# A change to a kernel

A Trainium2 kernel in raw Bass. Each change is traced through the code before it is run; then its result is given, and at the end why.

## The inputs

From the reference program:

~~~python
D_MODEL = 1024
BATCH = 1
SEQ = 512
DEPTH = 1
N_MEM = 256
POOL_WIDTH = D_MODEL
POOL_WINDOWS = (2, 4, 8, 16)
POOL_GROUPS = len(POOL_WINDOWS)
POOL_GROUP_DIM = POOL_WIDTH // POOL_GROUPS
LRU_WIDTH = D_MODEL
LRU_HEADS = 8
LRU_HEAD_DIM = LRU_WIDTH // LRU_HEADS
LRU_CONV = 4
LRU_C = 8.0
SCONV_WIDTH = D_MODEL
SCONV_K = 3
N_BRANCH = 3
SPLIT_POINTS = (POOL_WIDTH,
                POOL_WIDTH + LRU_WIDTH,
                POOL_WIDTH + LRU_WIDTH + SCONV_WIDTH,
                POOL_WIDTH + LRU_WIDTH + 2 * SCONV_WIDTH,
                POOL_WIDTH + LRU_WIDTH + 3 * SCONV_WIDTH)
IN_COLS = POOL_WIDTH + LRU_WIDTH + 3 * SCONV_WIDTH + N_BRANCH * D_MODEL
X_HEADS = 4
X_HEAD_DIM = D_MODEL // X_HEADS
D_FF = -(-8 * D_MODEL // (3 * 256)) * 256
ALPHA = (2 * DEPTH) ** 0.25
BETA = (8 * DEPTH) ** -0.25
LN_EPS = 1e-5
kernel_name = "hybrid_pool_rglru_shortconv_deepnorm"
~~~

The reference program's inputs, by name, type and shape:

~~~text
x: float32 [1, 512, 1024]
mem: float32 [1, 256, 1024]
w_in: float32 [1, 1024, 8192]
b_in: float32 [1, 8192]
pool_w: float32 [1, 4, 256, 256]
pool_scale: float32 [1, 1024]
lru_conv_w: float32 [1, 4, 1024]
lru_conv_b: float32 [1, 1024]
lru_w_r: float32 [1, 8, 128, 128]
lru_b_r: float32 [1, 1024]
lru_w_i: float32 [1, 8, 128, 128]
lru_b_i: float32 [1, 1024]
lru_lambda: float32 [1, 1024]
lru_w_out: float32 [1, 1024, 1024]
sconv_w: float32 [1, 3, 1024]
sconv_w_out: float32 [1, 1024, 1024]
w_mix_out: float32 [1, 1024, 1024]
xa_w_q: float32 [1, 1024, 1024]
xa_w_k: float32 [1, 1024, 1024]
xa_w_v: float32 [1, 1024, 1024]
xa_w_o: float32 [1, 1024, 1024]
ffn_w_gate: float32 [1, 1024, 2816]
ffn_w_up: float32 [1, 1024, 2816]
ffn_w_down: float32 [1, 2816, 1024]
ln_g: float32 [1, 3, 1024]
ln_b: float32 [1, 3, 1024]
~~~

## The kernel

This version passes the check below. Parts that the changes do not touch are left out, as marked.

~~~python
from contextlib import ExitStack
import concourse.bass as bass
from concourse import mybir
ALU = mybir.AluOpType
ACT = mybir.ActivationFunctionType
AX = mybir.AxisListType
F32 = mybir.dt.float32
F32R = mybir.dt.float32r
P = 128
SPLIT_SLOTS = 4
RAW_SLOTS = 2
LOOKAHEAD = SPLIT_SLOTS - 1
# ... lines 13 to 21 left out
    def __init__(self, sem, credit=0):
        self.sem, self.credit = sem, credit
    def done(self, n):
        return n + (1 + self.credit)
def hybrid_layer(nc, x, mem, w_in, b_in, pool_w, pool_scale, lru_conv_w, lru_conv_b, lru_w_r, lru_b_r,
# ... lines 27 to 33 left out
    KT = D // P
# ... lines 35 to 40 left out
    GROUPS = len(POOL_WINDOWS)
# ... lines 42 to 45 left out
    A_ITERS = GROUPS
    B_SET, B_SETS, B_OUTS = 7, 6, 16
    B_STEPS = 1 + B_SET * B_SETS + B_OUTS - 1
    F_FIRST, F_SET, F_SETS = 4, 7, (HT - 2) // 2
    F_STEPS = F_FIRST + F_SET * F_SETS
    HEAD_STEPS = 6
    A0 = 0
    B0 = A0 + A_BODY * A_ITERS
# ... lines 54 to 63 left out
    with ExitStack() as ctx:
# ... lines 65 to 128 left out
            gates = sb("gates", [P, 2, KT, SEQ], F32, scope)
# ... lines 130 to 196 left out
        iv_done = signal("iv_done", 2)
        weights_used = signal("weights_used", SPLIT_SLOTS)
# ... lines 199 to 215 left out
        i_full = signal("i_full", 2)
# ... lines 217 to 220 left out
        gate_full = signal("gate_full")
        bt_hi = signal("bt_hi")
        b_chain = signal("b_chain")
# ... lines 224 to 236 left out
        w_lo = signal("w_lo", SPLIT_SLOTS)
# ... lines 238 to 248 left out
        lru_step = signal("lru_step", 1)
        sconv_step = signal("sconv_step", 6)
        out_step = signal("out_step", 4)
        bt_sum = signal("bt_sum")
        bt_lo = signal("bt_lo")
        bs_sum = signal("bs_sum")
        bc_sum = signal("bc_sum")
        g0_used = signal("g0_used")
        br_lo = signal("br_lo")
        out_mul = signal("out_mul")
# ... lines 259 to 274 left out
        CONV, POOL, LRU, SCONV, LN = 3, 3, 6, 3, 4
        def cols(w, first):
            return w[0].rearrange("(k p) n -> p k n", p=P)[:, :, bass.ds(first, COLS)]
        def k_rows(w, first):
            return w[0].rearrange("(k p) n -> p k n", p=P)[:, bass.ds(first, 2), :]
        LOADS = {"A": (0, 0, 3, 2), "C": (12, 8, 0, 0), "D": (14, 10, 0, 0),
                 "E": (20, 16, 0, 0), "F": (22, 18, 0, 0), "G": (23, 19, 1, 1)}
        FIRST = {"A": A0, "B": B0, "C": C0, "D": D0, "E": E0, "F": F0, "G": G0}
        BODY = {"A": A_BODY, "B": 0, "C": 0, "D": 0, "E": 0, "F": 0, "G": G_BODY}
        def wait_raw(eng, phase, it, unit):
# ... lines 285 to 287 left out
            n = unit // 2 if not (phase == "A" and unit > S_UNIT) else (unit - unit % 2) // 2 - unit % 2
            before, each = LOADS[phase][unit % 2], LOADS[phase][2 + unit % 2]
            eng.wait_ge(raw_in[unit % 2], 16 * (it * each + (before + n + 1)))
        def step_no(phase, it, s):
            return it * BODY[phase] + (FIRST[phase] + s)
        def is_small(phase, s):
            return phase == "A" and s % A_BODY // 2 == S_UNIT
# ... lines 295 to 302 left out
        TF1, TF2, TF4, TF3 = range(4)
        BT1, BT2 = (ta[:, 0], ta[:, 1]), (ta[:, 2], ta[:, 3])
        BT3, BT4 = (tb[:, 0], tb[:, 1]), (tb[:, 3], tb[:, 2])
# ... lines 306 to 334 left out
        def out_step_no(c):
            return 1 + B_SET * (B_SETS - 1) + 4 if c == 0 else B_SET * B_SETS + c
# ... lines 337 to 340 left out
        def bs_at(s, n):
            return bs_sum.done(4 * s + (1, 3, 2, 4).index(n))
        def bc_at(s, name):
            return bc_sum.done(3 * s + ("C11", "C22", "C12").index(name))
        def gate_at(s, name):
            return gate_full.done(8 * s + 2 * ("C11", "C21", "C22", "C12").index(name) + 1)
        def gate_c(s, row, tok):
# ... lines 348 to 360 stand in the diff
        T2, T1, T3, T4 = (xa[:, 6], xa[:, 7]), (xb[:, 0], xb[:, 1]), (xb[:, 2], xb[:, 3]), (xc[:, 0], xc[:, 1])
        def blocked(ap):
            return ap.rearrange("p (k n) -> p k n", k=4)
        def a11(s):
            return quarter(0)
        def a12(s):
            return quarter(1) if s % 2 == 0 else blocked(gb[:, 1, :])
# ... lines 368 to 388 left out
        def c_at(s, name):
            order = ("C11", "C22", "C12") if s < F_SETS - 1 else ("C22", "C11", "C12")
            return c_sum.done(3 * s + order.index(name))
        def silu_at(s, name):
            return silu_full.done(2 + 4 * (s // 2) + ("C11", "C22", "C21", "C12").index(name))
# ... lines 394 to 423 left out
        def _(sp):
            def load(phase, it, unit, *copies, sem=None):
                sp.wait_ge(w_lo.sem, w_lo.done(step_no(phase, it, 2 * unit - 3)))
# ... lines 427 to 442 left out
            load("A", 0, 1, (col_slot(1), cols(w_in, 0)))
            def rest_of_a(i, c0):
                load("A", i, 2, (col_slot(2), cols(w_in, c0 + 3 * D)))
                load_small(i)
                load("A", i, 4, (col_slot(4), cols(w_in, c0 + 4 * D)))
                load("A", i, 5, (col_slot(5), cols(w_in, c0 + 2 * D)))
            def load_small(i):
                small = slot(3)
                load("A", i, S_UNIT,
# ... lines 452 to 458 left out
            with sp.Fori(0, A_ITERS - 1) as i:
                rest_of_a(i, i * COLS)
                load("A", i, A_BODY // 2, (col_slot(0), cols(w_in, i * COLS + (D + COLS))))
                load("A", i, A_BODY // 2 + 1, (col_slot(1), cols(w_in, i * 2 * P + COLS)))
            rest_of_a(A_ITERS - 1, (A_ITERS - 1) * COLS)
# ... lines 464 to 470 left out
            sp.wait_ge(w_lo.sem, w_lo.done(A0 + A_BODY * A_ITERS - 4))
            gate_load(b11(0), 0, 0, 0, b11_in(0)[0])
            sp.wait_ge(w_lo.sem, w_lo.done(A0 + A_BODY * A_ITERS - 2))
            gate_load(b21(0), 0, 1, 0, b21_in(0)[0])
            sp.wait_ge(weights_used.sem, weights_used.done(A0 + A_BODY * A_ITERS - 5))
            gate_load(b22(0), 0, 1, 1, b22_in(0)[0])
            sp.wait_ge(w_lo.sem, w_lo.done(A0 + A_BODY * A_ITERS - 1))
            gate_load(b12(0), 0, 0, 1, b12_in(0)[0])
            for s in range(1, B_SETS):
                sp.wait_ge(w_lo.sem, w_lo.done(B0 + b_step(s - 1, "P5")))
# ... lines 481 to 484 left out
                else:
                    sp.wait_ge(w_lo.sem, w_lo.done(B0 + b_step(s - 2, "P4")))
                gate_load(b22(s), s, 1, 1, b22_in(s)[0])
                sp.wait_ge(w_lo.sem, w_lo.done(B0 + b_step(s - 1, "P7")))
                gate_load(b21(s), s, 1, 0, b21_in(s)[0])
                sp.wait_ge(w_lo.sem, w_lo.done(B0 + b_step(s - 1, "P3")))
                gate_load(b12(s), s, 0, 1, b12_in(s)[0])
            sp.wait_ge(bs_sum.sem, bs_at(B_SETS - 1, 2))
            out_load(0)
            sp.wait_ge(w_lo.sem, w_lo.done(B0 + b_step(B_SETS - 1, "P7")))
            out_load(1)
            sp.wait_ge(bs_sum.sem, bs_at(B_SETS - 1, 4))
            out_load(2)
            sp.wait_ge(w_lo.sem, w_lo.done(B0 + b_step(B_SETS - 1, "P3")))
            out_load(3)
            for n in range(4, B_OUTS):
                before = [m for m in range(n) if out_quarter(m) == out_quarter(n)][-1]
                sp.wait_ge(w_lo.sem, w_lo.done(B0 + out_step_no(before)))
# ... lines 503 to 516 left out
            sp.wait_ge(w_lo.sem, w_lo.done(F0 + 1))
            block_load(a11(0), 0, 0, 0, a11_in(0)[0])
            sp.wait_ge(w_lo.sem, w_lo.done(F0 + 3))
# ... lines 520 to 528 left out
            for s in range(2, F_SETS):
                sp.wait_ge(s_sum.sem, s_at(s - 2, 4))
                sp.wait_ge(w_lo.sem, w_lo.done(F0 + f_step(s - 2, "P2")))
                block_load(a12(s), s, 0, 1, a12_in(s)[0])
                sp.wait_ge(w_lo.sem, w_lo.done(F0 + f_step(s - 2, "P4")))
                block_load(a22(s), s, 1, 1, a22_in(s)[0])
                sp.wait_ge(s_sum.sem, s_at(s - 1, 3))
                sp.wait_ge(w_lo.sem, w_lo.done(F0 + f_step(s - 1, "P1")))
# ... lines 537 to 539 left out
            sp.wait_ge(w_lo.sem, w_lo.done(F0 + f_step(F_SETS - 2, "P4")))
            sp.wait_ge(s_sum.sem, s_at(F_SETS - 1, 3))
            sp.wait_ge(w_lo.sem, w_lo.done(F0 + f_step(F_SETS - 1, "P1")))
# ... lines 543 to 555 left out
        def _(pool):
# ... lines 557 to 559 left out
                                    pattern=[[-1, P]], channel_multiplier=1).then_inc(consts.sem, 1)
            nc.gpsimd.iota(tok1[:], pattern=[[1, POOL_PAD]], base=1, channel_multiplier=0,
                           allow_small_or_imprecise_dtypes=True).then_inc(consts.sem, 1)
            for dst, src in param_rows()[3:]:
                pool.dma_start(dst, src).then_inc(rows_in, 16)
            def split(phase, s):
                n, slot = FIRST[phase] + s, ring(phase, s)
                pool.wait_ge(w_hi.sem, w_hi.done(n))
# ... lines 568 to 574 stand in the diff
                    j = i * 2 + l
                    pool.wait_ge(conv_step.sem, conv_step.done(j * CONV + 2))
                    pool.wait_ge(i_full.sem, i_full.done(j))
                    nc.gpsimd.tensor_tensor(ig[l], ig[l], v[:, l, :], ALU.mult).then_inc(iv_done.sem, 1)
            pool.wait_ge(bc_sum.sem, bc_at(B_SETS - 1, "C12"))
            pool.dma_start(mem_nat[:], mem[0].rearrange("(t p) d -> p t d", p=P)).then_inc(mem_in, 16)
            pool.wait_ge(weights_used.sem, weights_used.done(C0 - 1))
# ... lines 582 to 594 left out
            pool.wait_ge(w_lo.sem, w_lo.done(F0 + f_step(F_SETS - 1, "P4")))
            load_gb(2)
        @block.tensor
        def _(pe):
# ... lines 599 to 602 left out
            def weights_ready(phase, it, s):
                pe.wait_ge(w_lo.sem, w_lo.done(step_no(phase, it, s)))
            def col_unit(phase, it, unit, bank, mh, ml, width=SEQ, first=None):
                for half in range(2):
# ... lines 607 to 609 left out
                    for l in range(2):
# ... lines 611 to 615 left out
                        if first and half == 1 and l == 0:
                            last.then_inc(first.sem, 1)
# ... lines 618 to 655 left out
            def a_pass(i, first=False):
                j1 = i * 2 + 1
                if first:
                    pe.wait_ge(xt_lo.sem, xt_lo.done(3))
                    half_tokens("A", 0, 0, 0, {(0, 0): lambda: turn_x(TT - 1)})
# ... lines 661 to 666 left out
                    half_tokens("A", 0, 0, 1, {})
                else:
                    pe.wait_ge(i_full.sem, i_full.done(i * 2 - 2))
                    col_unit("A", i, 0, 0, xT_h, xT_l)
                pe.wait_ge(i_full.sem, i_full.done(i * 2 - 1))
                col_unit("A", i, 1, 2, xT_h, xT_l)
                pe.wait_ge(sconv_step.sem, sconv_step.done(i * (2 * SCONV) - SCONV))
                col_unit("A", i, 2, 4, xT_h, xT_l)
                weights_ready("A", i, 6)
                pe.wait_ge(p_lo.sem, p_lo.done(j1))
                pe.wait_ge(par_done.sem, par_done.done(0))
                pe.wait_ge(out_step.sem, out_step.done(i * 2 - 1))
# ... lines 679 to 684 left out
                weights_ready("A", i, 7)
# ... lines 686 to 694 left out
                col_unit("A", i, 4, 4, xT_h, xT_l)
                pe.wait_ge(ypool.sem, ypool.done(j1))
                col_unit("A", i, 5, 6, xT_h, xT_l)
            a_pass(0, first=True)
            with pe.Fori(1, A_ITERS) as i:
                a_pass(i)
            def product(phase, n, bank, x_part_, fresh):
                weights_ready(phase, 0, n)
                h_, l_ = (w[:, ring(phase, n), :].rearrange("p (k n) -> p k n", k=4) for w in (wh, wl))
                mh, ml = x_part_
                for l in range(2):
                    for k in range(4):
                        last = mm3(ps[:, bank, l * 256:(l + 1) * 256],
                                   h_[:, k, l * P:(l + 1) * P], l_[:, k, l * P:(l + 1) * P],
# ... lines 709 to 731 stand in the diff
                for l in range(2):
                    for k in range(4):
                        last = mm3(ps[:, out_banks(u)[l], :],
                                   h_[:, k, l * P:(l + 1) * P], l_[:, k, l * P:(l + 1) * P],
                                   mh[:, 4 * half + k, :], ml[:, 4 * half + k, :],
                                   half == 0 and k == 0, half == 1 and k == 3)
                last.then_inc(weights_used.sem, 1)
            pe.wait_ge(i_full.sem, i_full.done(KT - 1))
            gate_1(0)
            for s in range(B_SETS):
                if s == 0:
                    pe.wait_ge(bt_lo.sem, bt_lo.done(0))
                elif s == 1:
                    pe.wait_ge(sconv_step.sem, sconv_step.done(SCONV * (KT - 1)))
                else:
                    pe.wait_ge(bc_sum.sem, bc_at(s - 2, "C12"))
                product("B", b_step(s, "P5"), bd_bank(s), BT1, True)
                pe.wait_ge(b_chain.sem, b_chain.done(3 * s))
                if s == 0:
                    pe.wait_ge(bt_lo.sem, bt_lo.done(1))
                product("B", b_step(s, "P6"), ba_bank(s), BT2, False)
                if s >= 2:
                    pe.wait_ge(bc_sum.sem, bc_at(s - 2, "C11"))
                product("B", b_step(s, "P2"), bb_bank(s), x_part(1, 0), True)
                pe.wait_ge(b_chain.sem, b_chain.done(3 * s + 1))
                if s == 0:
                    pe.wait_ge(bt_lo.sem, bt_lo.done(2))
                product("B", b_step(s, "P7"), ba_bank(s), BT3, False)
                if s < B_SETS - 1:
# ... lines 761 to 764 left out
                if s == 0:
                    pe.wait_ge(bt_lo.sem, bt_lo.done(3))
                product("B", b_step(s, "P4"), ba_bank(s), BT4, False)
                pe.wait_ge(bc_sum.sem, bc_at(s, "C22"))
# ... lines 769 to 772 left out
            pe.wait_ge(out_mul.sem, out_mul.done(11))
# ... lines 774 to 817 left out
            for k in range(4):
                k_ready("C", 0, k, k)
                for t in range(TT):
                    if k == 0 and t == 0:
                        pe.wait_ge(out_mul.sem, out_mul.done(13))
                    if k == 0 and t == 1:
                        pe.wait_ge(out_mul.sem, out_mul.done(15))
# ... lines 825 to 844 left out
            for h in range(HEADS):
                if h == 0:
                    pe.wait_ge(xt_lo.sem, xt_lo.done(12 + 1))
                elif h > 1:
# ... lines 849 to 876 left out
                col_unit("D", 0, 3 * h + 2, 4, xT_h, xT_l, first=q_first)
# ... lines 878 to 935 left out
            def product_1(s):
                if s >= 2:
                    if s % 2 == 0:
                        pe.wait_ge(silu_full.sem, silu_at(s - 2, "C21"))
# ... lines 940 to 942 left out
            def product_2(s):
                if s >= 2:
                    pe.wait_ge(c_sum.sem, c_at(s - 2, "C11"))
                elif s == 1:
# ... lines 947 to 950 left out
            for s in range(F_SETS):
                final = s == F_SETS - 1
                if not final:
# ... lines 954 to 960 left out
                if s >= 2:
                    pe.wait_ge(c_sum.sem, c_at(s - 2, "C12"))
# ... lines 963 to 967 left out
                if final:
# ... lines 969 to 975 left out
                pe.wait_ge(c_sum.sem, c_at(s, "C22"))
                product("F", f_step(s, "P3"), d_bank(s), x_blocks[1, 1], False)
            for k in range(G_BODY):
                k_ready("G", 0, k, 2 * KT + k)
                for t in (2, 0, 3, 1):
                    if k == 0 and t == 0:
                        pe.wait_ge(c_sum.sem, c_at(F_SETS - 2, "C12"))
                        pe.wait_ge(silu_full.sem, silu_at(F_SETS - 2, "C21"))
# ... lines 984 to 997 left out
        def _(act):
            def split(phase, it, s):
                s += LOOKAHEAD
                act.wait_ge(weights_used.sem, weights_used.done(step_no(phase, it, s - SPLIT_SLOTS)))
                if is_small(phase, s):
                    act.wait_ge(small_in, 48 * (it + 1))
                elif s % 2 == 0:
                    wait_raw(act, phase, it, s // 2)
                src, size = raw_part(phase, s)
                nc.scalar.activation(wh[:, ring(phase, s), 0:size], src, ACT.Copy).then_inc(w_hi.sem, 1)
            def turned(first, t, bank, dst, width):
                for half in range(2):
                    act.wait_ge(xt_full.sem, xt_full.done(first + half))
# ... lines 1011 to 1037 left out
                                     ACT.Square, bias=neg_mean[:, t:t + 1],
                                     accum_out=squares[:, t:t + 1]).then_inc(squares_done.sem, 1)
                act.wait_ge(squares_done.sem, squares_done.done(tile))
                nc.scalar.activation(dev[:, t:t + 1], squares[:, t:t + 1], ACT.Sqrt, scale=1.0 / D,
                                     bias=eps[:]).then_inc(dev_full.sem, 1)
            for s in (p_hi, i_full):
                act.sem_inc(s.sem, s.credit)
            for dst, src in param_rows()[:3]:
# ... lines 1046 to 1052 stand in the diff
                    wait_raw(act, "A", 0, 0)
                    nc.scalar.activation(wh[:, 1, :], raw[:, 0, 1024:2048], ACT.Copy).then_inc(w_hi.sem, 1)
            split("A", 0, -1)
            act.wait_ge(soft_step.sem, soft_step.done(1))
            nc.scalar.activation(soft[:, 2, :], soft[:, 1, :], ACT.Exp).then_inc(soft_exp.sem, 1)
            def gate_chains(i):
                act.wait_ge(weights_used.sem, weights_used.done(step_no("A", i, 7)))
                act.wait_ge(lru_step.sem, lru_step.done(i * (2 * LRU) - 1))
# ... lines 1061 to 1073 left out
                for l in range(2):
                    act.wait_ge(lru_step.sem, lru_step.done(i * (2 * LRU) + l))
                    nc.scalar.activation(sq[l], sq[l], ACT.Sqrt).then_inc(sq_full.sem, 1)
            split("A", 0, 0)
# ... lines 1078 to 1083 left out
            def gate_high(s, product):
# ... lines 1085 to 1087 left out
                elif product == "P2":
                    w_high("B", n, b12(s), b12_in(s))
                elif product == "P4":
                    w_high("B", n, b22(s), b22_in(s))
                elif product == "P5":
                    w_high("B", n, bs1(s), (bs_sum.sem, bs_at(s, 1)))
                elif product == "P6":
                    w_high("B", n, b11(s), (bs_sum.sem, bs_at(s, 2)))
                elif product == "P7":
                    w_high("B", n, b21(s), (bs_sum.sem, bs_at(s, 3)))
                else:
                    w_high("B", n, b12(s), (bs_sum.sem, bs_at(s, 4)))
            def out_high(c):
                w_high("B", out_step_no(c), quarter(out_quarter(c)), out_in(c))
            def bt_high(n, dst, src):
                act.wait_ge(bt_sum.sem, bt_sum.done((2, 4, 7, 9)[n]))
                nc.scalar.activation(dst[0], tf[:, src], ACT.Copy).then_inc(bt_hi.sem, 1)
            def a_pass(i, last=False):
# ... lines 1106 to 1117 stand in the diff
                        l = s - 2
                        j = i * 2 + l
                        if l == 0:
                            act.wait_ge(cur_set.sem, cur_set.done(i))
                        act.wait_ge(weights_used.sem, weights_used.done(step_no("A", i, 1)))
                        act.wait_ge(conv_step.sem, conv_step.done(j * CONV - 1))
                        nc.scalar.activation(zl[:, LRU_TAPS - 1:], ps[:, l, :], ACT.Identity,
                                             bias=cur[:, B_LRU, l:l + 1]).then_inc(zl_full.sem, 1)
                        act.wait_ge(zl_full.sem, zl_full.done(j))
                        act.wait_ge(iv_done.sem, iv_done.done(j - 2))
# ... lines 1128 to 1134 left out
                    if s == 4:
                        act.wait_ge(weights_used.sem, weights_used.done(step_no("A", i, 3)))
# ... lines 1137 to 1145 left out
                    if s in (6, 7):
                        l = s - 6
                        j = i * 2 + l
                        act.wait_ge(weights_used.sem, weights_used.done(step_no("A", i, 5)))
# ... lines 1150 to 1154 left out
                    if s in (10, 11):
# ... lines 1156 to 1158 left out
                        act.wait_ge(out_step.sem, out_step.done(j - 2))
                        nc.scalar.activation(o[:, l, :], ch[:, 0:SEQ], ACT.Identity,
                                             scale=cur[:, SC_W0, l:l + 1]).then_inc(o_tap0.sem, 1)
                if not last:
                    split("A", i, A_BODY)
            with act.Fori(0, A_ITERS - 1) as i:
                a_pass(i)
            a_pass(A_ITERS - 1, last=True)
# ... lines 1167 to 1169 left out
            def gate_sigmoid(s, row, tok, src):
                for l in range(2):
                    tile = 4 * (s % 2) + 2 * row + l
                    nc.scalar.activation(gate_c(s, row, tok)[:, l, :], src[:, l, :], ACT.Sigmoid,
                                         bias=par[:, B_GATE0 + s // 2, tile:tile + 1]).then_inc(gate_full.sem, 1)
            def gate_of(s, name, row, tok):
                act.wait_ge(bc_sum.sem, bc_at(s, name))
                gate_sigmoid(s, row, tok, gate_c(s, row, tok))
            def gate_21(s):
                act.wait_ge(weights_used.sem, b_used(s, "P4"))
# ... lines 1180 to 1196 stand in the diff
                final, nxt = s == B_SETS - 1, s + 1
                if final:
                    out_high(0)
                else:
                    gate_high(nxt, "P1")
                if s:
                    gate_of(s - 1, "C12", 0, 1)
                else:
                    act.wait_ge(bt_lo.sem, bt_lo.done(2))
                    bt_high(3, BT4, TF4)
                if s:
                    act.wait_ge(bc_sum.sem, bc_at(s - 1, "C12"))
                keep_b(s, "P6", bq)
                if final:
# ... lines 1211 to 1214 left out
                if s:
                    act.wait_ge(bc_sum.sem, bc_at(s - 1, "C22"))
                keep_b(s, "P7", br)
                if final:
# ... lines 1219 to 1222 left out
                else:
                    gate_high(nxt, "P5")
                    act.wait_ge(bc_sum.sem, bc_at(s, "C11"))
                    keep_b(nxt, "P1", bp1)
                    gate_high(nxt, "P6")
                gate_of(s, "C11", 0, 0)
                if final:
                    out_high(3)
                else:
                    gate_high(nxt, "P2")
                gate_21(s)
                gate_of(s, "C22", 1, 1)
                if final:
                    out_high(4)
                else:
                    gate_high(nxt, "P7")
            gate_of(B_SETS - 1, "C12", 0, 1)
# ... lines 1240 to 1346 left out
            def next_high(s, product):
                if product == "P1":
                    w_high("F", f_step(s, "P1"), a11(s), a11_in(s))
                elif product == "P2":
                    w_high("F", f_step(s, "P2"), a12(s), a12_in(s))
                elif product == "P4":
                    w_high("F", f_step(s, "P4"), a22(s), a22_in(s))
                elif product == "P6":
                    w_high("F", f_step(s, "P6"), blocked(s2[:]), sum_ready(s, 2))
                elif product == "P5":
                    w_high("F", f_step(s, "P5"), blocked(s1[:]), sum_ready(s, 1))
                elif product == "P7":
# ... lines 1359 to 1364 left out
            def keep_q(s):
                if s:
                    act.wait_ge(c_sum.sem, c_at(s - 1, "C12"))
                keep_chain(s, "P6", q_sum, a_bank(s))
            def keep_r(s):
                if s:
                    act.wait_ge(c_sum.sem, c_at(s - 1, "C22"))
                keep_chain(s, "P7", r_sum, a_bank(s))
            for s in range(F_SETS - 1):
                gate, nxt = s % 2 == 0, s + 1
                near_end = nxt == F_SETS - 1
                next_high(nxt, "P1")
                if not gate:
                    silu_of(s - 1, "C12", 0, 1)
                keep_q(s)
                next_high(s, "P4")
                if gate:
                    silu_of(s, "C11", 0, 0)
                next_high(s, "P3")
                keep_r(s)
                next_high(nxt, "P6" if near_end else "P2")
                act.wait_ge(c_sum.sem, c_at(s, "C11"))
                keep_chain(nxt, "P1", p1, a_bank(nxt))
                next_high(nxt, "P5" if near_end else "P6")
                if gate:
                    silu_of(s, "C22", 1, 1)
# ... lines 1391 to 1397 left out
                next_high(nxt, "P7" if near_end else "P5")
                next_high(nxt, "P2" if near_end else "P7")
            final = F_SETS - 1
            silu_of(final - 1, "C12", 0, 1)
            keep_q(final)
            next_high(final, "P4")
            next_high(final, "P3")
            keep_r(final)
            split("G", 0, -3)
            act.wait_ge(h_full.sem, h_full.done(HT - 5))
            act.wait_ge(w_lo.sem, w_lo.done(F0 + f_step(final, "P3")))
# ... lines 1409 to 1425 left out
        def _(dve):
            def split(phase, it, s):
                s += LOOKAHEAD
                dve.wait_ge(w_hi.sem, w_hi.done(step_no(phase, it, s)))
                src, size = raw_part(phase, s)
                slot = ring(phase, s)
                nc.vector.tensor_tensor(wl[:, slot, 0:size], src, wh[:, slot, 0:size].bitcast(F32),
                                        ALU.subtract).then_inc(w_lo.sem, 1)
            def turned(first, t, bank, dst_h, dst):
                for half in range(2):
                    part = (slice(None), slice(4 * half, 4 * half + 4), slice(t * P, (t + 1) * P))
                    dve.wait_ge(xt_hi.sem, xt_hi.done(first + half))
# ... lines 1438 to 1483 left out
            for s in (w_lo, conv_step, pool_step, p_lo, lru_step, sconv_step, out_step):
                dve.sem_inc(s.sem, s.credit)
            nc.vector.memset(eps[:], LN_EPS).then_inc(pads.sem, 1)
            for g, window in enumerate(POOL_WINDOWS):
                nc.vector.memset(inv_win[:, g:g + 1], 1.0 / window).then_inc(pads.sem, 1)
            dve.wait_ge(consts.sem, consts.done(1))
            nc.vector.reciprocal(tok1[:], tok1[:]).then_inc(corr_step.sem, 1)
            dve.wait_ge(corr_step.sem, corr_step.done(0))
            for g, window in enumerate(POOL_WINDOWS):
                nc.vector.tensor_scalar(corr[:, g, :], tok1[:], float(window), 1.0, ALU.mult,
# ... lines 1494 to 1501 stand in the diff
            nc.vector.tensor_copy(par[:, 0:DECAY, :].rearrange("p r k -> p (r k)"),
                                  ps[:, 7, 0:DECAY * KT]).then_inc(par_done.sem, 1)
            dve.wait_ge(par_done.sem, par_done.done(0))
            n_soft = [0]
            def soft_op(ins):
                ins.then_inc(soft_step.sem, 1)
                dve.wait_ge(soft_step.sem, soft_step.done(n_soft[0]))
# ... lines 1509 to 1558 left out
                nc.vector.scalar_tensor_tensor(out=ws[l], in0=ws[l], scalar=inv_win[:, bass.ds(i, 1)],
                                               in1=u[l][:, POOL_PAD:], op0=ALU.mult,
                                               op1=ALU.subtract).then_inc(pool_step.sem, 1)
            def pool_low(i, l):
                dve.wait_ge(p_hi.sem, p_hi.done(i * 2 + l))
                nc.vector.tensor_tensor(p_l[:, l, :], ws[l], p_h[:, l, :].bitcast(F32),
                                        ALU.subtract).then_inc(p_lo.sem, 1)
            def lru_clamp(i):
# ... lines 1567 to 1591 stand in the diff
                j = i * 2 + l
                dve.wait_ge(weights_used.sem, weights_used.done(step_no("A", i, 9)))
                dve.wait_ge(c_full.sem, c_full.done(j))
                dve.wait_ge(sconv_step.sem, sconv_step.done(j * SCONV - 1))
                nc.vector.scalar_tensor_tensor(out=ch[:, SCONV_TAPS - 1:], in0=ps[:, 4 + l, :],
                                               scalar=cur[:, B_H, l:l + 1], in1=c[:, l, :], op0=ALU.add,
                                               op1=ALU.mult).then_inc(sconv_step.sem, 1)
                dve.wait_ge(o_tap0.sem, o_tap0.done(j))
# ... lines 1600 to 1605 left out
            def conv_out(i, l):
                j = i * 2 + l
                if l == 0:
                    dve.wait_ge(weights_used.sem, weights_used.done(step_no("A", i, 11)))
                dve.wait_ge(sconv_step.sem, sconv_step.done(j * SCONV + 2))
                nc.vector.scalar_tensor_tensor(out=cnv_f[:, bass.ds(j, 1), :].rearrange("p k s -> p (k s)"),
                                               in0=ps[:, 6 + l, :], scalar=cur[:, B_B, l:l + 1],
                                               in1=o[:, l, :], op0=ALU.add, op1=ALU.mult).then_inc(out_step.sem, 1)
            def w_low(phase, n, src):
                slot = ring(phase, n)
                dve.wait_ge(w_hi.sem, w_hi.done(FIRST[phase] + n))
                nc.vector.tensor_tensor(wl[:, slot, :].rearrange("p (k n) -> p k n", k=4), src,
                                        wh[:, slot, :].rearrange("p (k n) -> p k n", k=4).bitcast(F32),
                                        ALU.subtract).then_inc(w_lo.sem, 1)
# ... lines 1620 to 1624 left out
            def gate_sum_1(s):
                if s:
                    dve.wait_ge(bs_sum.sem, bs_at(s - 1, 4))
                    dve.wait_ge(w_lo.sem, w_lo.done(B0 + b_step(s - 1, "P6")))
# ... lines 1629 to 1631 left out
            def gate_sum_3(s):
                dve.wait_ge(bs_sum.sem, bs_at(s, 1))
                dve.wait_ge(*b11_in(s))
                nc.vector.tensor_tensor(b21(s), b11(s), b21(s), ALU.subtract).then_inc(bs_sum.sem, 1)
            def gate_sum_2(s):
                dve.wait_ge(bs_sum.sem, bs_at(s, 3))
                dve.wait_ge(w_lo.sem, w_lo.done(B0 + b_step(s, "P1")))
                nc.vector.tensor_tensor(b11(s), bs1(s), b11(s), ALU.subtract).then_inc(bs_sum.sem, 1)
            def gate_sum_4(s):
                dve.wait_ge(bs_sum.sem, bs_at(s, 2))
                dve.wait_ge(w_lo.sem, w_lo.done(B0 + b_step(s, "P2")))
# ... lines 1643 to 1649 left out
            def bt_1():
                h11, l11, h12, l12 = (b.bitcast(F32) for b in x_part(0, 0) + x_part(0, 1))
                bt_op(TF1, h12, h11, ALU.subtract)
                bt_op(TF1, tf[:, TF1], l12, ALU.add)
                bt_op(TF1, tf[:, TF1], l11, ALU.subtract)
            def bt_2():
                h22, l22 = (b.bitcast(F32) for b in x_part(1, 1))
                bt_op(TF2, h22, tf[:, TF1], ALU.subtract)
                bt_op(TF2, tf[:, TF2], l22, ALU.add)
            def bt_3():
                h12, l12, h22, l22 = (b.bitcast(F32) for b in x_part(0, 1) + x_part(1, 1))
                bt_op(TF3, h22, h12, ALU.subtract)
                bt_op(TF3, tf[:, TF3], l22, ALU.add)
                bt_op(TF3, tf[:, TF3], l12, ALU.subtract)
            def bt_4():
                h21, l21 = (b.bitcast(F32) for b in x_part(1, 0))
                bt_op(TF4, h21, tf[:, TF2], ALU.subtract)
                bt_op(TF4, tf[:, TF4], l21, ALU.add)
            def bt_low(n, dst, src):
                dve.wait_ge(bt_hi.sem, bt_hi.done(n))
                nc.vector.tensor_tensor(dst[1], tf[:, src], dst[0].bitcast(F32), ALU.subtract).then_inc(bt_lo.sem, 1)
            split("A", 0, 0)
            def a_pass(i, lag_at, last=False):
                dve.wait_ge(out_step.sem, out_step.done(i * 2 - 1))
# ... lines 1674 to 1676 left out
                for s in range(A_BODY):
                    if s and not (last and s >= A_BODY - LOOKAHEAD):
                        split("A", i, s)
                    if last and s == 0:
                        bt_1()
                    if last and s == 1:
                        bt_2()
                    if last and s == 5:
# ... lines 1685 to 1700 stand in the diff
                    if s == 3:
                        conv_taps(i, 1)
                        v_low(i, 0)
                    if s == 4:
                        v_low(i, 1)
                        for l in range(2):
                            pool_tile(i, l, lag_at)
                        for l in range(2):
                            pool_low(i, l)
                    if s == 7:
                        for l in range(2):
                            if l == 0:
                                dve.wait_ge(weights_used.sem, weights_used.done(step_no("A", i, 6)))
                            nc.vector.tensor_scalar(
                                act32[:, bass.ds(i * 2 + l, 1), :].rearrange("p k s -> p (k s)"),
# ... lines 1716 to 1723 stand in the diff
                        sconv(i, 1)
                if last:
                    gate_low(0, "P2")
                else:
                    split("A", i, A_BODY)
                for l in range(2):
                    conv_out(i, l)
            with dve.Fori(0, A_ITERS - 1) as i:
                a_pass(i, dve.snap(POOL_PAD - (POOL_WINDOWS[0] << i)))
            a_pass(A_ITERS - 1, POOL_PAD - POOL_WINDOWS[-1], last=True)
            def gate_11(s):
                dve.wait_ge(weights_used.sem, b_used(s, "P2"))
                dve.wait_ge(b_chain.sem, b_chain.done(3 * s))
                nc.vector.tensor_tensor(gate_c(s, 0, 0), two(ps[:, bb_bank(s), :]), two(bp1[:]),
                                        ALU.add).then_inc(bc_sum.sem, 1)
            def gate_22(s):
                dve.wait_ge(weights_used.sem, b_used(s, "P5"))
                dve.wait_ge(b_chain.sem, b_chain.done(3 * s + 2))
                nc.vector.tensor_tensor(gate_c(s, 1, 1), two(ps[:, bd_bank(s), :]), two(br[:]),
                                        ALU.add).then_inc(bc_sum.sem, 1)
            def gate_12(s):
                dve.wait_ge(weights_used.sem, b_used(s, "P3"))
                dve.wait_ge(b_chain.sem, b_chain.done(3 * s + 1))
                nc.vector.tensor_tensor(gate_c(s, 0, 1), two(ps[:, bd_bank(s), :]), two(bq[:]),
                                        ALU.add).then_inc(bc_sum.sem, 1)
            def use_g0(s, name, row, tok):
                f = 4 * (s % 2) + 2 * row
                y = act32[:, f:f + 2, tok * 256:(tok + 1) * 256]
                dve.wait_ge(gate_full.sem, gate_at(s, name))
                nc.vector.tensor_tensor(y, y, gate_c(s, row, tok), ALU.mult).then_inc(g0_used.sem, 1)
            def merge(u):
                branch = u // 4
                dve.wait_ge(weights_used.sem, out_used(2 * u + 1))
                for l in range(2):
                    g = gates[:, branch, 2 * (u % 4) + l, :]
                    nc.vector.tensor_tensor(g, g, ps[:, out_banks(u)[l], :], ALU.mult).then_inc(out_mul.sem, 1)
                for l in range(2):
                    f = 2 * (u % 4) + l
                    dve.wait_ge(out_mul.sem, out_mul.done(2 * u + l))
                    nc.vector.tensor_tensor(act32[:, f, :], act32[:, f, :], gates[:, branch, f, :],
                                            ALU.add).then_inc(out_add.sem, 1)
            def branch_low(branch, n):
# ... lines 1766 to 1775 stand in the diff
                    gate_low(nxt, "P1")
# ... lines 1777 to 1784 stand in the diff
                gate_low(s, "P4")
                gate_low(s, "P3")
                gate_11(s)
                if final:
                    branch_low(0, 2)
                    out_low(1)
                    branch_low(0, 3)
                    gate_22(s)
                    out_low(2)
# ... lines 1794 to 1810 stand in the diff
                else:
                    gate_low(nxt, "P7")
            for n in range(5, B_OUTS):
                out_low(n)
                if n < 9:
                    branch_low(1, n - 5)
                if n >= 6 and n % 2 == 0:
# ... lines 1818 to 1864 left out
            for h in range(HEADS):
                base = HEAD_STEPS * h
                for s in range(HEAD_STEPS):
                    if h or s > 2:
                        split("D", 0, base + s)
                    if s == 2:
# ... lines 1871 to 1874 left out
                        if h == 0:
                            turned(16, 2, 4, xT_h, xT_l)
                            dve.wait_ge(w_lo.sem, w_lo.done(D0 + POOL_STEPS[-1]))
# ... lines 1878 to 1937 left out
            def gated_free(s, name):
                if s == 0:
                    dve.wait_ge(h_full.sem, h_full.done(1))
                elif s % 2 == 0:
                    dve.wait_ge(h_full.sem, h_full.done(2 + 4 * (s // 2 - 1) + ("C11", "C22", "C21", "C12").index(name)))
            def c_11(s):
                gated_free(s, "C11")
# ... lines 1945 to 1948 left out
            def c_22(s):
                gated_free(s, "C22")
# ... lines 1951 to 1954 left out
            def c_12(s):
                gated_free(s, "C12")
# ... lines 1957 to 1965 left out
            def h_21(s):
                dve.wait_ge(weights_used.sem, f_used(s, "P4"))
                dve.wait_ge(silu_full.sem, silu_at(s - 1, "C21"))
# ... lines 1969 to 1977 left out
            dve.wait_ge(w_lo.sem, w_lo.done(F0 + POOL_STEPS[-1]))
# ... lines 1979 to 1996 left out
            for s in range(F_SETS - 1):
                up, nxt = s % 2 == 1, s + 1
                near_end = nxt == F_SETS - 1
                c_11(s)
                next_low(nxt, "P1")
                sum_4(s)
                if up:
                    h_of(s, "C11", 0, 0)
                next_low(s, "P4")
                sum_1(nxt)
                next_low(s, "P3")
                sum_2(nxt)
                c_22(s)
                next_low(nxt, "P6" if near_end else "P2")
                sum_3(nxt)
                next_low(nxt, "P5" if near_end else "P6")
                if up:
                    h_of(s, "C22", 1, 1)
                    h_21(s)
                next_low(nxt, "P7" if near_end else "P5")
                c_12(s)
                next_low(nxt, "P2" if near_end else "P7")
                if up:
                    h_of(s, "C12", 0, 1)
            final = F_SETS - 1
            sum_4(final)
            next_low(final, "P4")
            next_low(final, "P3")
            c_22(final)
            split("G", 0, -3)
            h_of(final, "C22", 1, 1)
            stage(hidden[:, 0, :], 2 * KT, 0)
            c_11(final)
            split("G", 0, -2)
            h_of(final, "C11", 0, 0)
            stage(hidden[:, 1, :], 2 * KT + 1, 1)
            h_21(final)
            split("G", 0, -1)
            stage(hidden[:, 2, :], 2 * KT + 2, 2)
            c_12(final)
            h_of(final, "C12", 0, 1)
# ... lines 2038 to 2065 left out
~~~

## The check

Each version is built for the chip and then run in the instruction-level simulator with its race detector on. The run must end, and the outputs must be finite and agree with the reference within bounds. A version can fail by a data race, a semaphore race, a deadlock, NaN or inf, wrong values, a read of memory that it has not written, or a refusal by the build. The simulator fills memory that was never written with NaN and refuses most reads of bytes that still belong to an earlier tile.

## Change 1, to the kernel above

~~~diff
--- before.py
+++ after.py
@@ -348,13 +348,13 @@
             f = 4 * (s % 2) + 2 * row
             return gates[:, (1, 0, 1)[s // 2], f:f + 2, tok * 256:(tok + 1) * 256]
         def ba_bank(s):
-            return (0, 4)[s % 2]
+            return (0, 3)[s % 2]
         def bb_bank(s):
-            return (1, 5)[s % 2]
+            return (1, 4)[s % 2]
         def bd_bank(s):
-            return (2, 6)[s % 2]
+            return (2, 5)[s % 2]
         def out_banks(u):
-            return ((3, 7), (0, 1), (4, 5), (2, 6), (3, 7), (4, 5), (0, 1), (2, 3))[u]
+            return ((6, 7), (0, 1), (2, 3), (4, 5), (6, 7), (4, 5), (0, 1), (2, 3))[u]
         (X11, X21, X12, X22, T2F) = range(5)
         x_blocks = {(0, 0): (xa[:, 0], xa[:, 1]), (0, 1): (xa[:, 2], xa[:, 3]),
                     (1, 0): (x12[:, 0], x12[:, 1]), (1, 1): (xa[:, 4], xa[:, 5])}
@@ -568,7 +568,6 @@
                 pool.wait_ge(w_lo.sem, w_lo.done(n - 1))
                 nc.gpsimd.tensor_tensor(wl[:, slot, :], raw_part(phase, s)[0], wh[:, slot, :].bitcast(F32),
                                         ALU.subtract).then_inc(w_lo.sem, 1)
-            split("A", 0)
             pool.sem_inc(iv_done.sem, iv_done.credit)
             with pool.Fori(0, A_ITERS) as i:
                 for l in range(2):
@@ -709,23 +708,25 @@
                                    mh[:, k, :], ml[:, k, :], fresh and l == 0 and k == 0, k == 3, shared=True)
                 last.then_inc(weights_used.sem, 1)
             def gate_1(s):
-                if s == 1:
-                    pe.wait_ge(out_step.sem, out_step.done(KT - 1))
-                elif s >= 2:
+                if s >= 2:
                     pe.wait_ge(gate_full.sem, gate_at(s - 2, "C21"))
                 product("B", b_step(s, "P1"), ba_bank(s), x_part(0, 0), True)
             def out_half(c):
                 u, half = c // 2, c % 2
                 mh, ml = ((lru_h, lru_l), (cnv_h, cnv_l))[u // 4]
                 pe.wait_ge(br_lo.sem, br_lo.done(4 * (u // 4) + 2 * half + 1))
+                if c == 0:
+                    pe.wait_ge(out_step.sem, out_step.done(KT - 1))
                 if c == 2:
-                    pe.wait_ge(bc_sum.sem, bc_at(B_SETS - 2, "C12"))
+                    pe.wait_ge(bc_sum.sem, bc_at(B_SETS - 2, "C11"))
                     pe.wait_ge(gate_full.sem, gate_at(B_SETS - 2, "C21"))
                 if c == 4:
+                    pe.wait_ge(bc_sum.sem, bc_at(B_SETS - 2, "C12"))
+                    pe.wait_ge(gate_full.sem, gate_at(B_SETS - 1, "C21"))
+                if c == 6:
                     pe.wait_ge(bc_sum.sem, bc_at(B_SETS - 1, "C12"))
-                    pe.wait_ge(gate_full.sem, gate_at(B_SETS - 1, "C21"))
                 if c >= 8 and half == 0:
-                    pe.wait_ge(out_mul.sem, out_mul.done(2 * (u - 4 if u == 4 else u - 3) + 1))
+                    pe.wait_ge(out_mul.sem, out_mul.done(2 * (0, 3, 1, 2)[u - 4] + 1))
                 n = out_step_no(c)
                 weights_ready("B", 0, n)
                 h_, l_ = (w[:, ring("B", n), :].rearrange("p (k n) -> p k n", k=4) for w in (wh, wl))
@@ -1046,7 +1047,7 @@
                 act.dma_start(dst, src).then_inc(rows_in_act, 16)
             for t in range(TT):
                 turned(2 * t, t, 2 * t, xT_h, P)
-                if t == 0:
+                if t == 1:
                     act.wait_ge(first_in, 16)
                     nc.scalar.activation(wh[:, 0, :], raw[:, 0, 0:1024], ACT.Copy).then_inc(w_hi.sem, 1)
                 if t == 2:
@@ -1106,12 +1107,16 @@
                 for s in range(A_BODY):
                     if s and not (last and s >= A_BODY - LOOKAHEAD):
                         split("A", i, s)
+                    if last and s == 8:
+                        act.wait_ge(weights_used.sem, weights_used.done(step_no("A", i, 7)))
+                        bt_high(0, BT1, TF1)
+                        bt_high(1, BT2, TF2)
                     if last and s == 9:
                         gate_high(0, "P1")
-                        bt_high(0, BT1, TF1)
                     if last and s == 10:
                         gate_high(0, "P5")
-                        bt_high(1, BT2, TF2)
+                        act.wait_ge(bt_lo.sem, bt_lo.done(0))
+                        bt_high(2, BT3, TF3)
                     if last and s == 11:
                         gate_high(0, "P6")
                     if s in (2, 3):
@@ -1180,17 +1185,14 @@
                 if s == 0:
                     act.wait_ge(out_step.sem, out_step.done(KT - 1))
                     act.wait_ge(iv_done.sem, iv_done.done(KT - 1))
-                    act.wait_ge(lru_step.sem, lru_step.done(LRU * KT - 1))
                 if s // 2 == 2:
-                    act.wait_ge(g0_used.sem, g0_used.done(7))
+                    act.wait_ge(g0_used.sem, g0_used.done((3, 7)[s % 2]))
                 gate_sigmoid(s, 1, 0, two(ps[:, ba_bank(s), :]))
             def branch_high(branch, n):
                 dst, src = ((lru_h, lru_f), (cnv_h, cnv_f))[branch]
                 nc.scalar.activation(dst[:, 2 * n:2 * n + 2, :], src[:, 2 * n:2 * n + 2, :],
                                      ACT.Copy).then_inc(br_hi.sem, 1)
             gate_high(0, "P2")
-            act.wait_ge(bt_lo.sem, bt_lo.done(0))
-            bt_high(2, BT3, TF3)
             keep_b(0, "P1", bp1)
             gate_high(0, "P7")
             for s in range(B_SETS):
@@ -1494,8 +1496,9 @@
                                         ALU.max).then_inc(corr_step.sem, 1)
             for t in range(TT):
                 turned(2 * t, t, 2 * t, xT_h, xT_l)
+                if t == 1:
+                    split("A", 0, -3)
                 if t == 2:
-                    dve.wait_ge(w_lo.sem, w_lo.done(A0))
                     split("A", 0, -2)
             split("A", 0, -1)
             dve.wait_ge(par_full.sem, par_full.done(0))
@@ -1567,25 +1570,27 @@
                 for l in range(2):
                     dve.wait_ge(t_full.sem, t_full.done(i * 2 + l))
                     nc.vector.tensor_scalar(sq[l], rt[l], TINY, None, ALU.max).then_inc(lru_step.sem, 1)
-            def lru_rest(i):
-                def after(n, l):
-                    dve.wait_ge(lru_step.sem, lru_step.done(i * (2 * LRU) + (2 * n + l)))
+            def after(i, n, l):
+                dve.wait_ge(lru_step.sem, lru_step.done(i * (2 * LRU) + (2 * n + l)))
+            def lru_decay(i):
                 for l in range(2):
                     nc.vector.scalar_tensor_tensor(out=rt[l], in0=ae[l], scalar=1.0, in1=rt[l], op0=ALU.add,
                                                    op1=ALU.mult).then_inc(lru_step.sem, 1)
                 for l in range(2):
-                    after(1, l)
+                    after(i, 1, l)
                     nc.vector.tensor_scalar(rt[l], rt[l], -1.0, 1.0, ALU.mult, ALU.add).then_inc(lru_step.sem, 1)
+            def lru_input(i):
                 for l in range(2):
                     dve.wait_ge(sq_full.sem, sq_full.done(i * 2 + l))
                     nc.vector.scalar_tensor_tensor(out=sq[l], in0=ae[l], scalar=1.0, in1=sq[l], op0=ALU.add,
                                                    op1=ALU.mult).then_inc(lru_step.sem, 1)
                 for l in range(2):
                     dve.wait_ge(iv_done.sem, iv_done.done(i * 2 + l))
-                    after(3, l)
+                    after(i, 3, l)
                     nc.vector.tensor_tensor(sq[l], sq[l], ig[l], ALU.mult).then_inc(lru_step.sem, 1)
+            def lru_scan(i):
                 for l in range(2):
-                    after(4, l)
+                    after(i, 4, l)
                     nc.vector.tensor_tensor_scan(lru_f[:, bass.ds(i * 2 + l, 1), :].rearrange("p k s -> p (k s)"),
                                                  rt[l], sq[l], 0.0, ALU.mult, ALU.add).then_inc(lru_step.sem, 1)
             def sconv(i, l):
@@ -1685,16 +1690,19 @@
                         bt_3()
                     if last and s == 6:
                         bt_4()
+                    if last and s == 8:
+                        bt_low(0, BT1, TF1)
+                        bt_low(1, BT2, TF2)
                     if last and s == 9:
                         gate_low(0, "P1")
                         gate_sum_1(0)
-                        bt_low(0, BT1, TF1)
+                        gate_sum_3(0)
+                        gate_sum_2(0)
+                        lru_decay(i)
                     if last and s == 10:
                         gate_low(0, "P5")
-                        gate_sum_3(0)
-                        gate_sum_2(0)
-                        bt_low(1, BT2, TF2)
                     if last and s == 11:
+                        bt_low(2, BT3, TF3)
                         gate_low(0, "P6")
                     if s == 2:
                         conv_taps(i, 0)
@@ -1716,8 +1724,10 @@
                                 ps[:, 6 + l, :], cur[:, POOL_SCALE, l:l + 1], None, ALU.mult).then_inc(ypool.sem, 1)
                     if s == 8:
                         lru_clamp(i)
-                    if s == 9:
-                        lru_rest(i)
+                    if s == 9 and not last:
+                        lru_decay(i)
+                        lru_input(i)
+                        lru_scan(i)
                     if s == 10:
                         sconv(i, 0)
                     if s == 11:
@@ -1766,10 +1776,9 @@
                 h_, l_, f_ = (b[:, 2 * n:2 * n + 2, :] for b in ((lru_h, lru_l, lru_f), (cnv_h, cnv_l, cnv_f))[branch])
                 dve.wait_ge(br_hi.sem, br_hi.done(4 * branch + n))
                 nc.vector.tensor_tensor(l_, f_, h_.bitcast(F32), ALU.subtract).then_inc(br_lo.sem, 1)
-            bt_low(2, BT3, TF3)
             gate_low(0, "P7")
             for s in range(B_SETS):
-                final, nxt, first = s == B_SETS - 1, s + 1, s < 2
+                final, nxt = s == B_SETS - 1, s + 1
                 if final:
                     out_low(0)
                 else:
@@ -1777,8 +1786,6 @@
                 if s == 0:
                     bt_low(3, BT4, TF4)
                 gate_sum_4(s)
-                if 1 <= s <= 2:
-                    use_g0(s - 1, "C12", 0, 1)
                 if final:
                     branch_low(0, 0)
                     branch_low(0, 1)
@@ -1794,17 +1801,29 @@
                     out_low(3)
                 else:
                     gate_sum_1(nxt)
+                    gate_22(s)
                     gate_low(nxt, "P5")
                     gate_sum_3(nxt)
                     gate_sum_2(nxt)
-                    gate_22(s)
                     gate_low(nxt, "P6")
-                    if first:
-                        use_g0(s, "C11", 0, 0)
+                    if s == 0:
+                        lru_input(A_ITERS - 1)
+                    elif s == 1:
+                        lru_scan(A_ITERS - 1)
+                    elif s == 2:
+                        use_g0(0, "C11", 0, 0)
+                        use_g0(0, "C21", 1, 0)
+                    elif s == 3:
+                        use_g0(0, "C12", 0, 1)
+                        use_g0(1, "C11", 0, 0)
                     gate_low(nxt, "P2")
-                    if first:
-                        use_g0(s, "C21", 1, 0)
-                        use_g0(s, "C22", 1, 1)
+                    if s == 2:
+                        use_g0(0, "C22", 1, 1)
+                    elif s == 3:
+                        use_g0(1, "C21", 1, 0)
+                    elif s == 4:
+                        use_g0(1, "C22", 1, 1)
+                        use_g0(1, "C12", 0, 1)
                 gate_12(s)
                 if final:
                     out_low(4)
~~~

### Trace

1. Inventory, in diff order.
   - PSUM map: `ba` (0,3), `bb` (1,4), `bd` (2,5), and a new `out_banks`.
   - Pool loses `split("A", 0)`.
   - PE: `gate_1` loses the `out_step` wait. `out_half` has new waits at c = 0, 2, 4, 6 and for c >= 8.
   - ACT: first `wh` slot at t == 1; BT1/BT2 highs at s == 8, BT3 at s == 10. `gate_21` loses the `lru_step` wait and its `g0_used` limit becomes (3,7).
   - DVE: `split("A", 0, -3)` added; LRU cut into decay, input and scan, the last two moved into B for the final pass. `bt_low`, `gate_sum_3`, `gate_sum_2`, `gate_22` and `use_g0` also move.

2. Banks entering B. Pass i puts unit 0 in 0,1, unit 1 in 2,3, units 2 and 4 in 4,5, unit 5 in 6,7. The waits on `i_full.done(i * 2 - 2)` and `i_full.done(i * 2 - 1)` before units 0 and 1 show that the gate chains release 0..3. Is bank 3 free for `gate_1(1)`, which now has no wait? `pe.wait_ge(i_full.sem, i_full.done(KT - 1))` stands before `gate_1(0)` on the same queue, so yes.

3. Banks 5 and 4 for set 1. P5(1) writes bank 5 after `sconv_step.done(SCONV * (KT - 1))`, index 21, the first step for j = 7, whose instruction reads `ps[:, 4 + l, :]` with l = 1. The j = 6 read of bank 4 has a lower index, and P2(1) into bank 4 is issued after P5(1). Both banks are clear.

4. Later sets. `gate_1(2)` rewrites bank 0 after C21(0), P5(2) rewrites bank 2 after C12(0), P2(2) rewrites bank 1 after C11(0). Sets 3 to 5 repeat this with their own parity. Banks of even and odd sets are disjoint.

5. Output banks. c = 0 (6,7) waits for the last `conv_out`, `out_step.done(7)`. c = 2 (0,1) needs `ba(4)` and `bb(4)`: C21(4) and C11(4) are waited for. c = 4 (2,3) needs `bd(4)` and `ba(5)`: C12(4) and C21(5). c = 6 (4,5) needs `bb(5)` and `bd(5)`: C12(5), which follows C11 and C22 in `bc_sum`.
   For u = 4..7 the previous owners are u = 0, 3, 1, 2, exactly `(0, 3, 1, 2)[u - 4]`. Phase C waits for `out_mul` 11, 13 and 15; owners u = 4..7 end in 6,7 / 4,5 / 0,1 / 2,3, and bank 6 now falls under u = 4, inside 11.

6. Can c = 10, now waiting for merge 3, deadlock? Merge 3 needs c = 7, which PE has issued. Its exact DVE position is left out (`if n >= 6 and n % 2 == 0`). If n = 6 begins with merge 0, merge 3 comes after `out_low(12)`, whose ring slot needs c = 8 only. No cycle shows.

7. Startup. `split("A", 0, -3)` gives s = 0 and waits for `w_hi.done(0)`. ACT makes that after `turned` for tile 1, behind `first_in`. DVE also does tile 1 first. PE waits for `xt_lo.done(3)`, tile 1, before its first product, and tile 3 is turned inside that product; neither tile 0 nor 1 needs w_lo 0. The dropped `w_lo.done(A0)` wait ordered Pool against DVE; one engine now makes both increments, and the VectorE queue is strict FIFO per the Trainium skill's PSUM page.

8. BT chain. `bt_sum` indices are 0–2, 3–4, 5–7, 8–9, so `(2, 4, 7, 9)` still fits. At s == 8 ACT waits for PE step 7, which needs `p_lo` and v from s <= 4, then emits BT1 and BT2; DVE answers with lows before `lru_clamp`. ACT at s == 10 waits for `bt_lo.done(0)`, already due at s == 8. DVE `bt_low(2)` at s == 11 meets ACT's s == 10. The call line of `gate_chains` is left out, but the printed order puts no cycle here. The aliases of `ta` are also left out; the added wait for step 7 orders PE's reads.

9. Sums. `gate_sum_1`, `gate_sum_3`, `gate_sum_2` keep the `bs_sum` order (1, 3, 2). `gate_sum_2(0)` waits for P1's `w_lo`, made just above it. ACT's P5 and P6 highs wait for sums 1 and 2, both at s == 9 on DVE now.

10. LRU counts. With LRU = 6 and i = 3 the base is 36: clamp 36,37; decay 38–41; input 42–45; scan 46,47. `after(i, 1)`, `after(i, 3)`, `after(i, 4)` wait for 38, 42, 44 (plus l): right. Input in B s = 0 waits for `sq_full` and `iv_done`, neither of which depends on B. Scan is at s = 1.

11. What did the removed `lru_step.done(LRU * KT - 1)` protect? First, `branch_high` reads `lru_f` with no wait of its own. Its calls appear under the final set, where ACT has already waited for `bc_at(s - 1, "C12")` with s = 5, an increment of the DVE queue after the scan. That read is ordered.
    Second, `gates` might share bytes with `rt`, `sq`, `ae`, `ig`. Sets 0 and 1 write `gates[:, 1]`, sets 2 and 3 `gates[:, 0]`. The latter come after the scan on DVE's queue. For `gates[:, 1]`, `gate_11(0)` now precedes `lru_input`, and its former shelter behind `iv_done` is gone too. The allocations that would decide this are left out, so no overlap is established.

12. `use_g0` order: s = 2 gives C11(0), C21(0), C22(0); s = 3 gives C12(0), C11(1), C21(1); s = 4 gives C22(1), C12(1). Index 3 ends set 0 and 7 ends set 1, matching `(3, 7)[s % 2]` for the rewriting sets 4 and 5. DVE's own `gate_11(4)` and `gate_11(5)` are ordered after the C11 reads of those bytes by their `b_chain` wait: ACT makes `keep_b(s, "P1")` only after waiting for `bc_at(s - 1, "C11")`, an increment that DVE issues after those reads. Each `gate_full` waited for was due at least one set earlier, C12(1) in ACT's s = 2.

13. `gate_22` earlier: it needs P5(s) and `b_chain.done(3 * s + 2)`, from `keep_b(s, "P7")`, which ACT issues before `gate_high(nxt, "P5")`. P7(s)'s low part was made in the preceding set. The bc order C11, C22, C12 is kept. No cycle.

14. Weighing. Bank reuse, counts and queue orders close on printed lines. The riskiest new access is `gate_11(0)` and `gate_21(0)` writing `gates[:, 1]` while the last LRU tiles are live; only the unseen layout decides it, while the scan falls before set 2's writes. For the new PSUM map, the riskiest access is P5(1) in bank 5, closed by the `sconv_step` wait. The forecast is a pass, with a data race as the main alternative.

Verdict before the run: it passes the check (chance of passing: 66 in 100).

### Result

The version failed with a data race.

~~~text
RaceCondition: Single-core race (core 0)
WRITE(gates) without proper synchronization with prior op READ(v) which is Pool instruction #20, but this WRITE is only synchronized with Pool instructions through #19.
Prior Instruction I-432 :  PL TensorTensor wait:S[i_full]>=R[Pool_tmp_429] out=[dt.float32@ig0_set:[[512, 128], [1, 512]]] in=[dt.float32@ig0_set:[[512, 128], [1, 512]], dt.float32@v_set:[[1024, 128], [1, 512]]] op=AluOpType.mult  update:S[iv_done]++1
Current Instruction I-8345 : DVE TensorTensor wait:S[b_chain]>=1 out=[dt.float32@gates_set+4096:[[8192, 128], [512, 2], [1, 256]]] in=[dt.float32@ps_set+512:[[4096, 128], [1, 512]], dt.float32@bp1_set:[[512, 128], [1, 512]]] op=AluOpType.add  update:S[bc_sum]++1
~~~

## Trying a fix

Step 11 found the lost shelter: current I-8345 is gate_11(0), writing gates+4096, gates[:, 1]; prior I-432 is Pool's ig0 multiply, l = 0, reading shared v. Pool #20 is required, #19 ordered. Moving lru_input removed the iv_done wait; gate_11(0) must wait for index 7, covering both tiles.

~~~diff
--- before.py
+++ after.py
@@ -1743,4 +1743,6 @@
             a_pass(A_ITERS - 1, POOL_PAD - POOL_WINDOWS[-1], last=True)
             def gate_11(s):
+                if s == 0:
+                    dve.wait_ge(iv_done.sem, iv_done.done(KT - 1))
                 dve.wait_ge(weights_used.sem, b_used(s, "P2"))
                 dve.wait_ge(b_chain.sem, b_chain.done(3 * s))
~~~

The wait orders gate_11(0), and every later DVE gate write, after both last Pool multiplies. No cycle appears: PE already needs i_full.done(KT - 1) before gate_1(0), and Pool otherwise needs conv_step from the final pass. gate_21(0) keeps its own iv_done wait. The remaining risk is that rt, sq, ae or ig also lies in gates[:, 1], or that an early BT write meets a live tile. Chance of passing: 75 in 100.

The patched version passed the check.

The pass confirms that this one wait removes the reported race, and that no second fault was hidden behind it in the simulator; the patched version was not run on a chip. It cures the fault, since `gate_11(0)` now waits for both last Pool multiplies. DVE can no longer issue that write, or what follows it in its queue, before those multiplies are done; `lru_input` stays in B.

## Why change 1 failed

A write into shared bytes must be ordered after the last read of them on another engine. The allocation of `v` and the lines that place `gates` are left out; that their bytes meet is known from the message.

Before the change, `lru_rest` ran at s == 9 of the last A pass, and its `iv_done` waits put DVE behind every Pool multiply before B. `gate_11` itself waits only for `weights_used` and `b_chain`.

A chip is exposed too: the Trainium skill's overview calls unsynchronised concurrent access a real hazard. Whether timing would ever let the write land early is not run.

The trace in hindsight. Step 11 reached the place: "`gate_11(0)` now precedes `lru_input`, and its former shelter behind `iv_done` is gone too". It then closed with "no overlap is established", which left the question open although the printed waits gave evidence on it. Its list of tensors that might share bytes with `gates`, `rt`, `sq`, `ae` and `ig`, also leaves out `v`.

The printed code pointed to the overlap. `gate_21` at s == 0 waits for `iv_done.done(KT - 1)` before `gate_sigmoid`. That activation reads `ps` and `par`, which Pool's multiplies do not write, and writes `gate_c`. Guarding the tensor `gates` is the likely purpose of the wait. `gate_11(0)` writes the same `gates[:, 1]` branch, and after the move had no such wait.

Step 11 also rested set 2's safety on DVE's queue position alone and did not examine ACT's `gate_21(2)` separately. That write is ordered as well: ACT first waits for `bc_at(1, "C12")`, an increment of `gate_12(1)`, which DVE issues after `lru_scan`.

Step 14 named the `gate_11(0)` write among the riskiest and a data race as the alternative, yet forecast a pass.

To carry over. When a block that holds a semaphore wait is moved later, list the reads and writes that now run before that wait, on the same engine and on engines that were ordered through it, and ask what orders each. A wait kept by another engine before writing the same tensor, on an engine that writes none of that instruction's sources, is evidence that the tensor's bytes are shared with the awaited engine's operands.
